# Per-head query norm: squares made on GpSimd, split into F32R high and low parts, and summed on TensorE against an F32R ones operand

A Trainium2 kernel in raw Bass, reviewed for correctness before it was run.

## The reference

~~~python
import jax, jax.numpy as jnp
from jax import lax
import numpy as np
D_MODEL = 1024
BATCH = 1
SEQ = 512
DEPTH = 2
N_META = 16
GRID_W = 64
N_HEADS = 8
N_KV_HEADS = 2
HEAD_DIM = 128
GQA_GROUP = N_HEADS // N_KV_HEADS
ATTN_WIDTH = N_HEADS * HEAD_DIM
KV_WIDTH = N_KV_HEADS * HEAD_DIM
ROT_HALF = HEAD_DIM // 2
ROPE_THETA = 10000.0
Q_BLOCK = 128
F_GROUPS = 4
F_GROUP_DIM = 128
F_WIDTH = F_GROUPS * F_GROUP_DIM
N_BRANCH = 2
IN_WIDTH = 2 * F_WIDTH + 2 * ATTN_WIDTH + 2 * KV_WIDTH + N_BRANCH * D_MODEL
EPS = 1e-6
kernel_name = "hybrid_fnet_axialgqa_gated_encoder"
def rms_norm(x, g):
    xf = x.astype(jnp.float32)
    y = xf * lax.rsqrt(jnp.mean(xf * xf, axis=-1, keepdims=True) + EPS)
    return (y * g.astype(jnp.float32)).astype(x.dtype)
def axial_angles(n_tokens):
    rows = n_tokens // GRID_W
    r = jnp.repeat(jnp.arange(rows, dtype=jnp.float32), GRID_W)
    c = jnp.tile(jnp.arange(GRID_W, dtype=jnp.float32), rows)
    pad = jnp.zeros((N_META,), jnp.float32)
    r = jnp.concatenate([pad, r])
    c = jnp.concatenate([pad, c])
    inv_freq = ROPE_THETA ** (-jnp.arange(0, ROT_HALF, 2, dtype=jnp.float32) / ROT_HALF)
    return r[:, None] * inv_freq[None, :], c[:, None] * inv_freq[None, :]
def rope_1d(x, ang):
    x1, x2 = jnp.split(x, 2, axis=-1)
    c = jnp.cos(ang)[:, None, :].astype(x.dtype)
    s = jnp.sin(ang)[:, None, :].astype(x.dtype)
    return jnp.concatenate([x1 * c - x2 * s, x2 * c + x1 * s], axis=-1)
def axial_rope(x, ang_r, ang_c):
    return jnp.concatenate([rope_1d(x[..., :ROT_HALF], ang_r), rope_1d(x[..., ROT_HALF:], ang_c)], axis=-1)
def attend(qb, k, v):
    scale = HEAD_DIM ** -0.5
    s = jnp.einsum('bqkgd,bskd->bkgqs', qb, k).astype(jnp.float32) * scale
    p = jax.nn.softmax(s, axis=-1).astype(v.dtype)
    return jnp.einsum('bkgqs,bskd->bqkgd', p, v)
def bidirectional_gqa(q, k, v):
    b, s_tot = q.shape[0], q.shape[1]
    n_real = s_tot - N_META
    q = q.reshape(b, s_tot, N_KV_HEADS, GQA_GROUP, HEAD_DIM)
    o_meta = attend(q[:, :N_META], k, v)
    q_real = q[:, N_META:].reshape(b, n_real // Q_BLOCK, Q_BLOCK, N_KV_HEADS, GQA_GROUP, HEAD_DIM)
    q_real = jnp.transpose(q_real, (1, 0, 2, 3, 4, 5))
    o_real = lax.map(lambda qb: attend(qb, k, v), q_real)
    o_real = jnp.transpose(o_real, (1, 0, 2, 3, 4, 5)).reshape(b, n_real, N_KV_HEADS, GQA_GROUP, HEAD_DIM)
    o = jnp.concatenate([o_meta, o_real], axis=1)
    return o.reshape(b, s_tot, ATTN_WIDTH)
def fourier_mix(u, w_mix):
    b, s, _ = u.shape
    uf = u.astype(jnp.float32).reshape(b, s, F_GROUPS, F_GROUP_DIM)
    z = jnp.fft.fft2(uf, axes=(1, 3), norm='ortho').real.astype(u.dtype)
    return jnp.einsum('bsgc,gcd->bsgd', z, w_mix).reshape(b, s, F_WIDTH)
def hybrid_layer(h, g_norm, w_in, b_gate, q_g, k_g, w_fmix, w_fproj, w_aproj, w_out, ang_r, ang_c):
    b, s, _ = h.shape
    xn = rms_norm(h, g_norm)
    proj = xn @ w_in
    p1 = F_WIDTH
    p2 = p1 + F_WIDTH
    p3 = p2 + ATTN_WIDTH
    p4 = p3 + KV_WIDTH
    p5 = p4 + KV_WIDTH
    p6 = p5 + ATTN_WIDTH
    f_val, f_gate, q, k, v, a_gate, gate_logits = jnp.split(proj, [p1, p2, p3, p4, p5, p6], axis=-1)
    y_f = (fourier_mix(f_val, w_fmix) * jax.nn.silu(f_gate)) @ w_fproj
    q = axial_rope(rms_norm(q.reshape(b, s, N_HEADS, HEAD_DIM), q_g), ang_r, ang_c)
    k = axial_rope(rms_norm(k.reshape(b, s, N_KV_HEADS, HEAD_DIM), k_g), ang_r, ang_c)
    v = v.reshape(b, s, N_KV_HEADS, HEAD_DIM)
    o = bidirectional_gqa(q, k, v)
    y_a = (o * jax.nn.silu(a_gate)) @ w_aproj
    gates = jax.nn.sigmoid(gate_logits + b_gate)
    g_f, g_a = jnp.split(gates, 2, axis=-1)
    return h + (g_f * y_f + g_a * y_a) @ w_out
def setup_inputs(seed: int = 0) -> dict:
    key = jax.random.key(seed)
    ks = jax.random.split(key, 12)
    f32 = jnp.float32
    x = jax.random.normal(ks[0], (BATCH, SEQ, D_MODEL), f32)
    meta_tokens = jax.random.normal(ks[1], (N_META, D_MODEL), f32)
    norm_g = 1.0 + 0.02 * jax.random.normal(ks[2], (DEPTH, D_MODEL), f32)
    w_in = jax.random.normal(ks[3], (DEPTH, D_MODEL, IN_WIDTH), f32) * D_MODEL ** -0.5
    b_gate = 0.02 * jax.random.normal(ks[4], (DEPTH, N_BRANCH * D_MODEL), f32)
    q_norm_g = 1.0 + 0.02 * jax.random.normal(ks[5], (DEPTH, HEAD_DIM), f32)
    k_norm_g = 1.0 + 0.02 * jax.random.normal(ks[6], (DEPTH, HEAD_DIM), f32)
    w_fmix = jax.random.normal(ks[7], (DEPTH, F_GROUPS, F_GROUP_DIM, F_GROUP_DIM), f32) * F_GROUP_DIM ** -0.5
    w_fproj = jax.random.normal(ks[8], (DEPTH, F_WIDTH, D_MODEL), f32) * F_WIDTH ** -0.5
    w_aproj = jax.random.normal(ks[9], (DEPTH, ATTN_WIDTH, D_MODEL), f32) * ATTN_WIDTH ** -0.5
    w_out = jax.random.normal(ks[10], (DEPTH, D_MODEL, D_MODEL), f32) * D_MODEL ** -0.5
    return {"x": x, "meta_tokens": meta_tokens, "norm_g": norm_g, "w_in": w_in, "b_gate": b_gate,
            "q_norm_g": q_norm_g, "k_norm_g": k_norm_g, "w_fmix": w_fmix, "w_fproj": w_fproj,
            "w_aproj": w_aproj, "w_out": w_out}
def reference(x, meta_tokens, norm_g, w_in, b_gate, q_norm_g, k_norm_g, w_fmix, w_fproj, w_aproj, w_out):
    b = x.shape[0]
    meta = jnp.broadcast_to(meta_tokens[None].astype(x.dtype), (b, N_META, x.shape[2]))
    h = jnp.concatenate([meta, x], axis=1)
    ang_r, ang_c = axial_angles(x.shape[1])
    for l in range(DEPTH):
        h = hybrid_layer(h, norm_g[l], w_in[l], b_gate[l], q_norm_g[l], k_norm_g[l], w_fmix[l],
                         w_fproj[l], w_aproj[l], w_out[l], ang_r, ang_c)
    return h[:, N_META:]
_drawn_inputs = setup_inputs
def setup_inputs(seed=0):
    import zlib
    import numpy as np
    out = dict(_drawn_inputs(seed))
    spreads = {}
    factors = {'norm_g': 5.81, 'b_gate': 8.0, 'q_norm_g': 8.0, 'k_norm_g': 8.0}
    for name, (base, spread) in spreads.items():
        noise = np.random.default_rng([zlib.crc32(name.encode()), seed]).standard_normal(out[name].shape)
        drawn = base * np.exp(spread * noise) if base else spread * noise
        out[name] = __import__('jax').numpy.asarray(drawn.astype(out[name].dtype))
    for name, factor in factors.items():
        out[name] = (out[name] * factor).astype(out[name].dtype)
    return out
~~~

## The kernel before

This version passed the check below.

Parts that the change does not touch are left out, as marked.

~~~python
from contextlib import ExitStack
import numpy as np
import concourse.bass as bass
from concourse import mybir
F32, F32R = mybir.dt.float32, mybir.dt.float32r
ALU, ACT, AX = mybir.AluOpType, mybir.ActivationFunctionType, mybir.AxisListType
P = 128
D, SEQ, DEPTH, META = 1024, 512, 2, 16
S = SEQ + META
NC = D // P
HALF = S // 2
HEADS, KV, GQA, HD = 8, 2, 4, 128
FG = 4
ROW_TILES = SEQ // P
KCH = 5
TAIL = 4 * P
NT = 88
NP_ = S // NT
EPS = 1e-6
SCALE = HD ** -0.5
QUARTER = 32
FT, FCH = 89, 3
FS = 266
FOLD = S // 2
assert DEPTH == 2
X_PARTS = ((0, 2), (2, 4), (4, NC))
C_FVAL, C_FGATE, C_Q, C_K, C_V = 0, 512, 1024, 2048, 2304
C_AGATE, C_GF, C_GA = 2560, 3584, 4608
T_K0, T_K1, T_Q0, T_V0, T_V1 = range(5)
T_HEAD = 5
T_FG0 = T_HEAD + 14
T_FOUR = T_HEAD + 16
T_MIX = T_FOUR + 7
T_OUT = T_MIX + 4 * NC
TL = T_OUT + NC
U_RMS, U_K0, U_K1, U_V0, U_Q0, U_V1 = range(6)
U_HEAD = 6
U_M0 = U_HEAD + 5 * HEADS
U_CW = U_M0 + KV
U_A = U_CW + 1
UL = U_A + FG
W_RMS, W_K0, W_K1 = range(3)
W_HEAD = 3
W_M0 = W_HEAD + 4 * HEADS
W_F = W_M0 + KV
WL = W_F + FG
O_V0, O_V1 = range(2)
O_HEAD = 2
O_M0 = O_HEAD + 2 * HEADS
O_SW = O_M0 + 2 * KV
O_B = O_SW + 1
OL = O_B + FG
QT_M0 = 4 * HEADS
QTL = QT_M0 + KV
ROPES = 10
R_H, R_K0, R_K1, R_Q0 = range(4)
R_QM = R_Q0 + HEADS
RL = R_QM + 1
Q_COL, M_COL = 8, 12
NORMS = 3
A_M0 = HEADS
ATT = A_M0 + KV
H_FG, H_MIX, HL = HEADS, HEADS + FG, HEADS + FG + 2 * NC
def program(nc, x, meta, norm_g, w_in, b_gate, q_g, k_g, w_fmix, w_fproj, w_aproj, w_out,
            eye, rope, dft_pos, dft_ch, out):
    with ExitStack() as ctx:
        def sb(name, shape, dt=F32):
            return ctx.enter_context(nc.sbuf_tensor(name, shape, dt))
        def ps(name, shape):
            return ctx.enter_context(nc.psum_tensor(name, shape, F32))
        def sem(name):
            return ctx.enter_context(nc.semaphore(name))
# ... lines 73 to 77 left out
        kvz = sb("kvz", [P, 4672], F32R)
        phase = sb("phase", [P, 2 * NC * S], F32R)
        arena = sb("arena", [P, 11 * S])
        rstd = sb("rstd", [P, S])
        rot = sb("rot", [P, 4, S])
        sqsum = sb("sqsum", [P, S])
        fgate = sb("fgate", [P, FG, S])
        ident = sb("ident", [P, P])
        ones = sb("ones", [P, P])
        ngain = sb("ngain", [P, DEPTH + 1, NC])
        bhalf = sb("bhalf", [P, DEPTH, 2 * NC])
        gains = sb("gains", [P, DEPTH, 4])
        ms = sb("ms", [P, 16])
        rs = sb("rs", [P, 16])
        halfneg = sb("halfneg", [P, 16])
        rmax = sb("rmax", [P, 2])
        nbias = sb("nbias", [P, 2])
        rsum = sb("rsum", [P, 2])
        rinv = sb("rinv", [P, 2])
        qm_sq = sb("qm_sq", [P, HEADS, META])
        agm = sb("agm", [P, HEADS, META])
        def region(t, at, *shape):
            n = int(np.prod(shape))
            v = t[:, at:at + n]
# ... lines 102 to 106 left out
        k_hi, k_lo = region(kvz, 0, KV, S), region(kvz, KV * S, KV, S)
        v_hi = region(kvz, 2 * KV * S, KV, KCH, P)
        v_lo = region(kvz, 2 * KV * S + KV * KCH * P, KV, KCH, P)
        z_hi, z_lo = region(kvz, 0, FG, S), region(kvz, FG * S, FG, S)
        m_hi, m_lo = region(phase, 0, NC, S), region(phase, NC * S, NC, S)
        pt_hi, pt_lo = region(phase, 0, 4, 4 * P), region(phase, 2048, 4, 4 * P)
        tail_hi, tail_lo = region(phase, 4096, 4 * P), region(phase, 4608, 4 * P)
        q_hi, q_lo = region(phase, 5120, S), region(phase, 5120 + S, S)
        qm_hi, qm_lo = region(phase, 6176, HEADS, META), region(phase, 6304, HEADS, META)
        xf_hi, xf_lo = region(phase, 0, 2, FT * FCH), region(phase, 534, 2, FT * FCH)
        pq_hi, pq_lo = region(phase, 1068, 2 * FCH, P), region(phase, 1836, 2 * FCH, P)
        cw_hi, cw_lo = region(phase, 2604, 2, FG, P), region(phase, 3628, 2, FG, P)
        ft_hi, ft_lo = region(phase, 4652, 2, FCH, FS), region(phase, 6248, 2, FCH, FS)
        def slot(n, k=1):
            return arena[:, n * S:(n + k) * S]
        prob = slot(0, 2).rearrange("p (a b) -> p a b", a=2)
        rp_sq, ag_raw, ag_th, silu, att = slot(4), slot(7), slot(8), slot(9), slot(10)
        diag = slot(10)
        ropes = [[slot(n) for n in (2, 3, 5, 6)], [fgate[:, n, :] for n in range(4)]]
        v_t = slot(7, 2).rearrange("p (a b) -> p a b", a=2)
        def span(at, n):
            return arena[:, at:at + n]
        fv = slot(0)
# ... lines 130 to 153 left out
        hsq_added = sem("hsq_added")
        turn_full, turn_free = sem("turn_full"), sem("turn_free")
        score_full, score_free = sem("score_full"), sem("score_free")
        mixed_full, mixed_free = sem("mixed_full"), sem("mixed_free")
        rs_ready = sem("rs_ready")
        diag_ready = sem("diag_ready")
        rot_loaded, rot_ready = sem("rot_loaded"), sem("rot_ready")
        swapped = [sem("swapped0"), sem("swapped1")]
        rsq_ready = sem("rsq_ready")
        rope_parts = sem("rope_parts")
        rope_ready = sem("rope_ready")
        rope_hi = sem("rope_hi")
        rope_done = sem("rope_done")
        v_hi_ready = sem("v_hi_ready")
        max_ready, bias_ready = sem("max_ready"), sem("bias_ready")
        rinv_ready, prob_ready = sem("rinv_ready"), sem("prob_ready")
        pt_hi_ready = sem("pt_hi_ready")
        tail_hi_ready = sem("tail_hi_ready")
        tanh_ready = sem("tanh_ready")
# ... lines 173 to 285 left out
        def _(pe):
# ... lines 287 to 294 left out
            def tile(l, T, k0=0, k1=NC, odd=None, hi=x_hi, lo=x_lo, chunks=NC, ahead=None):
                s = slot_of(T, odd)
                if k0 == 0:
                    pe.wait_ge(w_ready, l * TL + T + 3)
                    pe.wait_ge(tile_taken, l * TL + T + 1)
                for k in range(k0, min(k1, chunks)):
                    if ahead is not None:
                        ahead(k)
                    passes([acc[:, s, 0, 0:HALF], acc[:, s, 1, 0:HALF]], w_hi[:, s, k, :], w_lo[:, s, k, :],
                           cols(hi[:, k, :]), cols(lo[:, k, :]), k == 0, k == chunks - 1,
                           tile_done if k == chunks - 1 else None)
            def sum_squares(l, use, src):
                pe.wait_ge(turn_free, l * UL + use + 1)
                for t in range(NP_):
                    i = pe.matmul(turn[0:NT, t:t + 1], src[:, NT * t:NT * (t + 1)], ones[:, 0:1],
                                  start=True, stop=True)
                i.then_inc(turn_full, 1)
            def broadcast(l, n, use):
                pe.wait_ge(diag_ready, l * NORMS + n + 1)
                pe.wait_ge(score_free, l * WL + use + 1)
                for t in range(NP_):
                    c = NT * (t % 3)
                    i = pe.matmul(score[:, t // 3, c:c + NT], ones[0:NT, :],
                                  diag[0:NT, NT * t:NT * (t + 1)], start=True, stop=True)
                i.then_inc(score_full, 1)
            def turn_values(l, kv):
                pe.wait_ge(tile_taken, l * TL + T_V0 + kv + 3)
                pe.wait_ge(turn_free, l * UL + (U_V0, U_V1)[kv] + 1)
                pe.wait_ge(mixed_free, l * OL + O_V0 + kv + 1)
                for c in range(4):
                    i = pe.transpose(turn[:, c * P:(c + 1) * P], v_t[:, kv, c * P:(c + 1) * P], ident[:])
                i.then_inc(turn_full, 1)
                pe.transpose(mixed[0:META, 0:P], v_t[:, kv, TAIL:S], ident[:]).then_inc(mixed_full, 1)
            def q_norm(l, use, unit):
                pe.wait_ge(rsq_ready, l * ROPES + unit + 2)
                pe.wait_ge(turn_free, l * UL + use + 1)
                for t in range(ROW_TILES):
                    i = pe.matmul(turn[:, t:t + 1], rp_sq[:, META + P * t:META + P * (t + 1)], ones[:, 0:1],
                                  start=True, stop=True)
                i.then_inc(turn_full, 1)
            def scores(l, use, qhi, qlo, kv, n):
                pe.wait_ge(score_free, l * WL + use + 1)
                passes([score[0:n, 0, 0:HALF], score[0:n, 1, 0:HALF]], qhi, qlo,
                       cols(k_hi[:, kv, :]), cols(k_lo[:, kv, :]), True, True, score_full)
            def turn_probs(l, q, use, s, n, tail_at, tail_last):
                pe.wait_ge(turn_free, l * UL + use + 1)
                wait_apart(pe, prob_ready, l * QTL + q + 1)
                i = pe.transpose(mixed[0:META, tail_at:tail_at + n], prob[0:n, s, TAIL:S], ident[0:n, 0:n])
                if tail_last:
                    i.then_inc(mixed_full, 1)
                for c in range(4):
                    i = pe.transpose(turn[:, c * n:(c + 1) * n], prob[0:n, s, c * P:(c + 1) * P], ident[0:n, 0:n])
                i.then_inc(turn_full, 1)
            def weigh_values(l, use, last_use, kv, n):
                pe.wait_ge(turn_free, l * UL + last_use + 2)
                pe.wait_ge(mixed_free, l * OL + use + 1)
                for c in range(KCH):
                    rows = P if c < 4 else META
# ... lines 353 to 363 left out
            def head(l, h, kv, last=False):
                A, B = T_HEAD + 2 * h, T_HEAD + 1 + 2 * h
# ... lines 366 to 405 left out
            def positions(l, g):
                pe.wait_ge(score_free, l * WL + W_F + g + 2)
                pe.wait_ge(ft_ready, l + 1)
                for part, (bank, free, full, use) in enumerate(((turn, turn_free, turn_full, l * UL + U_A),
                                                               (mixed, mixed_free, mixed_full, l * OL + O_B))):
                    pe.wait_ge(free, use + g + 1)
                    for c in range(FCH):
                        r = part * FCH + c
# ... lines 414 to 418 left out
            for c in range(NC):
                for n, chunks in enumerate(X_PARTS):
                    if c == chunks[0]:
                        pe.wait_ge(x_loaded[n], 16 * (ROW_TILES + 1))
                if c >= 2:
                    pe.wait_ge(h_ready, by_dve(c - 2))
                if c >= 3:
                    pe.wait_ge(h_ready_odd, (c - 1) // 2)
                main, rest = (score[:, 0, :], score[:, 1, :]) if c % 2 == 0 else (turn, mixed)
                for t in range(ROW_TILES):
                    pe.transpose(main[:, t * P:(t + 1) * P], by_token[:, t, c * P:(c + 1) * P], ident[:])
                pe.transpose(rest[:, 0:META], meta_in[0:META, c * P:(c + 1) * P], ident[0:META, 0:META]
                             ).then_inc(x_turned, 1)
            pe.wait_ge(const_ready, 3)
            with pe.Fori(0, DEPTH) as l:
                def x_chunk(k):
                    pe.wait_ge(x_ready, l * NC + k + 3)
                tile(l, T_K0, ahead=x_chunk)
                pe.wait_ge(h_ready, by_dve(NC - 1))
                pe.wait_ge(h_ready_odd, NC // 2)
                pe.wait_ge(hsq_added, l * NC + NC + 2)
                sum_squares(l, U_RMS, sqsum)
                tile(l, T_K1, 0, 4)
                broadcast(l, 0, W_RMS)
                tile(l, T_K1, 4, NC)
                tile(l, T_Q0, 0, 4)
                pe.wait_ge(rsq_ready, l * ROPES + 2)
                sum_squares(l, U_K0, rp_sq)
                tile(l, T_Q0, 4, NC)
                pe.wait_ge(rsq_ready, l * ROPES + 3)
                sum_squares(l, U_K1, silu)
                tile(l, T_V0, 0, 4)
                broadcast(l, 1, W_K0)
                tile(l, T_V0, 4, NC)
                broadcast(l, 2, W_K1)
                tile(l, T_V1, 0, 5)
                turn_values(l, 0)
                tile(l, T_V1, 5, NC)
                q_norm(l, U_Q0, 2)
                turn_values(l, 1)
                with pe.Fori(0, GQA) as h:
                    head(l, h, 0)
                with pe.Fori(GQA, HEADS - 1) as h:
                    head(l, h, 1)
                head(l, HEADS - 1, 1, True)
                meta_query(l, 0)
                tile(l, T_FOUR, 0, 3)
                meta_query(l, 1)
# ... lines 467 to 474 left out
                pe.wait_ge(ft_loaded, l * 48 + 48)
                pe.wait_ge(turn_free, l * UL + U_CW + 1)
                pe.matmul(turn[:, :], ch_raw[:, 0:P], fm_raw, start=True, stop=True).then_inc(turn_full, 1)
                tile(l, T_FOUR + 1, 2, 3)
                pe.wait_ge(mixed_free, l * OL + O_SW + 1)
                pe.matmul(mixed[:, :], ch_raw[:, P:2 * P], fm_raw, start=True, stop=True).then_inc(mixed_full, 1)
                tile(l, T_FOUR + 1, 3, NC)
                pe.wait_ge(turn_free, l * UL + U_CW + 2)
                pe.wait_ge(mixed_free, l * OL + O_SW + 2)
                channels(l, 0)
# ... lines 485 to 508 left out
                with pe.Fori(0, NC // 2) as j:
                    tile(l, T_OUT + 2 * j, odd=0, hi=m_hi, lo=m_lo,
                         ahead=lambda k: pe.wait_ge(m_done, l * NC + k + 2))
                    tile(l, T_OUT + 1 + 2 * j, odd=1, hi=m_hi, lo=m_lo)
            pe.wait_ge(tile_taken, DEPTH * TL + 2)
            for n in range(2 * ROW_TILES):
                t, half = n // 2, n % 2
                if t >= 2:
                    pe.wait_ge(out_ready_odd if half else out_ready, t - 1)
                for c in range(4):
                    i = pe.transpose(acc[:, t % 2, half, c * P:(c + 1) * P],
# ... lines 520 to 522 left out
        def _(act):
            def split_hi(l, T, odd=None, n=NC):
                s = slot_of(T, odd)
                act.wait_ge(raw_landed[s], 8 * TL * l + 8 * (T - s) + 16)
                act.wait_ge(tile_done, l * TL + T + 1)
                act.activation(w_hi[:, s, 0:n, :], w_raw[:, s, 0:n, :], ACT.Copy).then_inc(w_hi_ready, 1)
            def absorb(n, c, s):
                act.wait_ge(xg_ready, n + 1)
                act.activation(x_hi[:, c, :], xg[:, s, :], ACT.Copy).then_inc(xh_ready, 1)
                act.wait_ge(hsq_added, n + 1)
                act.activation(hsq[:, s, :], h_t[:, c, :], ACT.Square).then_inc(hsq_ready, 1)
            def square(l, T, norm_use, rp=0):
                act.wait_ge(turn_full, l * UL + norm_use + 1)
                act.wait_ge(tile_taken, l * TL + T + 3)
                act.activation(silu if rp else rp_sq, ropes[rp][0], ACT.Square).then_inc(rsq_ready, 1)
            def q_square(l, T, norm_use, h):
                act.wait_ge(tile_taken, l * TL + T + 3)
                act.activation(qm_sq[:, h, :], ropes[0][0][:, 0:META], ACT.Square)
                square(l, T, norm_use)
            def k_hi_part(l, kv):
                act.wait_ge(score_free, l * WL + W_K0 + kv + 2)
                act.activation(k_hi[:, kv, :], ropes[kv][3], ACT.Copy).then_inc(rope_hi, 1)
            def q_hi_part(l, h, unit):
                act.wait_ge(rope_ready, l * ROPES + unit + 2)
                act.activation(qm_hi[:, h, :], ropes[0][2][:, 0:META], ACT.Copy)
                act.activation(q_hi, ropes[0][2], ACT.Copy).then_inc(rope_hi, 1)
            def value_hi(l, kv):
                act.wait_ge(turn_full, l * UL + (U_V0, U_V1)[kv] + 1)
                act.wait_ge(mixed_full, l * OL + O_V0 + kv + 1)
                act.activation(v_hi[0:META, kv, 4, :], mixed[0:META, 0:P], ACT.Copy)
                act.activation(v_hi[:, kv, 0:4, :], turn[:, :].rearrange("p (c d) -> p c d", c=4),
                               ACT.Copy).then_inc(v_hi_ready, 1)
            def exps(l, q, s, n, col, slot_use):
                act.wait_ge(turn_full, l * UL + slot_use + 1)
                act.wait_ge(bias_ready, l * QTL + q + 1)
                act.activation(halves(prob[0:n, s, :]), score[0:n, :, 0:HALF], ACT.Exp, bias=nbias[0:n, s:s + 1],
                               scale=rs[0:n, col:col + 1], accum_out=rsum[0:n, s:s + 1]).then_inc(score_free, 1)
            def probs_hi(l, use, n, at, o):
                act.wait_ge(mixed_full, l * OL + o)
                act.wait_ge(turn_full, l * UL + use + 1)
                act.activation(pt_hi[:, :, at:at + n], turn[:, 0:4 * n].rearrange("p (c q) -> p c q", c=4),
                               ACT.Copy).then_inc(pt_hi_ready, 1)
            def tail_hi_part(l, o, n):
                act.wait_ge(mixed_full, l * OL + o + 1)
                act.activation(tail_hi[0:META, 0:n], mixed[0:META, 0:n], ACT.Copy).then_inc(tail_hi_ready, 1)
            def gate_tanh(l, T, src):
                act.wait_ge(tile_taken, l * TL + T + 3)
                act.activation(ag_th, src, ACT.Tanh, scale=0.5).then_inc(tanh_ready, 1)
            def att_hi_part(l, n, o):
                act.wait_ge(mixed_free, l * OL + o + 2)
                act.activation(place(att_hi, n), made(n), ACT.Copy).then_inc(att_hi_ready, 1)
            def meta_exps(l, kv):
                exps(l, QT_M0 + kv, kv, 4 * META, M_COL + kv, U_M0 - 3 + kv)
            def meta_probs_hi(l, kv):
                probs_hi(l, U_M0 + kv, 4 * META, 0, O_M0 + 2 * kv)
                tail_hi_part(l, O_M0 + 2 * kv, 4 * META)
            def head(l, h, last=False):
                u, o, q = U_HEAD + 5 * h, O_HEAD + 2 * h, 4 * h
                exps(l, q, 0, P, Q_COL, u - 3)
                probs_hi(l, u, P, 0, o)
                exps(l, q + 1, 1, P, Q_COL + 1, u - 2)
                probs_hi(l, u + 1, P, P, o)
                exps(l, q + 2, 0, P, Q_COL + 2, u)
                if not last:
                    q_square(l, T_HEAD + 2 * h, u - 1, h + 1)
                probs_hi(l, u + 2, P, 2 * P, o)
                exps(l, q + 3, 1, P, Q_COL + 3, u + 1)
                split_hi(l, T_HEAD + 2 + 2 * h, odd=1)
                tail_hi_part(l, o, 4 * P)
                probs_hi(l, u + 3, P, 3 * P, o)
                if not last:
                    q_hi_part(l, h + 1, 3 + h)
                gate_tanh(l, T_HEAD + 1 + 2 * h, ag_raw)
                split_hi(l, T_HEAD + 3 + 2 * h, odd=0)
                att_hi_part(l, h, o + 1)
            def fold_hi_part(l, g):
                act.wait_ge(score_full, l * WL + W_F + g)
                act.wait_ge(folded, l * FG + g + 1)
                act.activation(xf_hi, fold, ACT.Copy).then_inc(fold_hi_ready, 1)
            def channels_hi_part(l, g):
                act.wait_ge(mixed_full, l * OL + O_B + g)
                act.wait_ge(score_full, l * WL + W_F + g + 1)
                act.activation(pq_hi[0:FT, :, :].rearrange("p (a c) n -> p a (c n)", a=2), score[0:FT, :, 0:FCH * P],
                               ACT.Copy).then_inc(pq_hi_ready, 1)
            def sines(l, g):
                act.wait_ge(z_hi_ready, l * FG + g + 1)
                act.wait_ge(mixed_full, l * OL + O_B + g + 1)
                act.activation(fb[:, 0:FOLD + 1], mixed[:, 0:FOLD + 1], ACT.Copy).then_inc(mixed_free, 1)
            def z_hi_part(l, g):
                act.wait_ge(z_gated, l * FG + g + 1)
                act.activation(z_hi[:, g, :], fz, ACT.Copy).then_inc(z_hi_ready, 1)
            def gate_of_mix(l, j, b):
                g = ga if b else gf
                act.wait_ge(tile_taken, l * TL + T_MIX + 4 * j + b + 3)
                act.activation(g, g, ACT.Tanh, scale=0.5,
                               bias=bhalf[:, l, bass.ds(NC * b + j, 1)]).then_inc(tanh_ready, 1)
            def mix(l, j):
                T = T_MIX + 4 * j
                split_hi(l, T + 4, odd=0)
                split_hi(l, T + 5, odd=1)
                act.wait_ge(m_ready, l * NC + j + 2)
                act.activation(m_hi[:, j, :], mm, ACT.Copy).then_inc(m_hi_ready, 1)
            for n, g in ((0, q_g), (2, k_g)):
                act.dma_start(gains[:, :, n:n + 1], g.rearrange("l (p o) -> p l o", o=1)).then_inc(param_in, 16)
# ... lines 627 to 631 left out
            for c in range(NC):
                if c % 2 == 0:
                    act.wait_ge(x_turned, c + 2)
                    act.activation(h_t[:, c + 1, META:S], turn[:, 0:SEQ], ACT.Copy).then_inc(h_ready_odd, 1)
                absorb(c, c, c % 2)
                if c == 3 or c == NC - 1:
                    split_hi(0, T_K0 + c // 4)
            with act.Fori(0, DEPTH) as l:
                split_hi(l, T_Q0)
                square(l, T_K0, U_RMS)
                split_hi(l, T_V0)
                square(l, T_K1, U_RMS, 1)
                split_hi(l, T_V1)
                q_square(l, T_Q0, U_K0, 0)
                k_hi_part(l, 0)
                split_hi(l, T_HEAD)
                q_hi_part(l, 0, 2)
                k_hi_part(l, 1)
                value_hi(l, 0)
                split_hi(l, T_HEAD + 1)
                value_hi(l, 1)
                with act.Fori(0, HEADS - 1) as h:
                    head(l, h)
# ... lines 655 to 663 left out
                fold_hi_part(l, 0)
                act.wait_ge(turn_full, l * UL + U_CW + 1)
                act.activation(cw_hi[:, 0], turn[:, :].rearrange("p (g c) -> p g c", g=FG),
                               ACT.Copy).then_inc(ft_hi_ready, 1)
                act.wait_ge(mixed_full, l * OL + O_SW + 1)
                act.activation(cw_hi[:, 1], mixed[:, :].rearrange("p (g c) -> p g c", g=FG),
                               ACT.Copy).then_inc(ft_hi_ready, 1)
                act.wait_ge(ft_loaded, l * 48 + 48)
                act.activation(ft_hi[0:FT], ft_raw[0:FT, :].rearrange("p (a b c) -> p a b c", a=2, b=FCH),
                               ACT.Copy).then_inc(ft_hi_ready, 1)
                split_hi(l, T_FOUR + 3)
                channels_hi_part(l, 0)
# ... lines 676 to 706 left out
            for t in range(ROW_TILES):
                act.wait_ge(out_turned, 2 * t + 2)
                act.activation(by_token[:, t, D // 2:D], acc[:, t % 2, 1, :], ACT.Copy).then_inc(out_ready_odd, 1)
        @block.vector
        def _(dve):
            def split_lo(l, T, odd=None, n=NC):
                s = slot_of(T, odd)
                dve.wait_ge(w_hi_ready, l * TL + T + 1)
                dve.tensor_tensor(w_lo[:, s, 0:n, :], w_raw[:, s, 0:n, :], w_hi[:, s, 0:n, :].bitcast(F32),
                                  ALU.subtract).then_inc(w_ready, 1)
            def result(s):
                return acc[:, s, :, 0:HALF]
            def take(l, T, dst, odd=None):
                dve.wait_ge(tile_done, l * TL + T + 3)
                dve.tensor_tensor(halves(dst), result(slot_of(T, odd)), halves(rstd[:]), ALU.mult
                                  ).then_inc(tile_taken, 1)
            def take_rope(l, T, unit, odd=None, rp=0):
                if not rp:
                    dve.wait_ge(rsq_ready, l * ROPES + unit + 1)
                    dve.wait_ge(rope_ready, l * ROPES + unit + 1)
                take(l, T, ropes[rp][0], odd)
            def absorb(n, gain_l, c, s):
                dve.wait_ge(x_ready, n + 1)
                dve.tensor_scalar(xg[:, s, :], h_t[:, c, :], ngain[:, gain_l, bass.ds(c, 1)], None,
                                  ALU.mult).then_inc(xg_ready, 1)
            def mean_squares(l, use, r, rows, at, n, scale, eps):
                dve.wait_ge(rs_ready, l * RL + r + 1)
                dve.wait_ge(turn_full, l * UL + use + 1)
                dve.tensor_scalar(ms[0:rows, at:at + n], turn[0:rows, 0:n], scale, eps, ALU.mult, ALU.add
                                  ).then_inc(turn_free, 1)
            def diagonals(l, r, n):
                dve.wait_ge(rs_ready, l * RL + r + 2)
                for t in range(NP_):
                    i = dve.tensor_scalar(diag[0:NT, NT * t:NT * (t + 1)], ident[0:NT, 0:NT], rs[0:NT, t:t + 1],
                                          None, ALU.mult)
                i.then_inc(diag_ready, 1)
            def rotate_cos(l, unit, table, T, rp=0, split=None):
                if split is not None:
                    dve.wait_ge(rope_done, l * ROPES + split + 1)
                dve.wait_ge(tile_taken, l * TL + T + 3)
                dve.tensor_tensor(ropes[rp][2], ropes[rp][0], rot[:, table, :], ALU.mult).then_inc(rope_parts, 1)
            def rotate_sin(l, unit, table, before, rp=0):
                dve.wait_ge(swapped[rp], 64 * before + 64)
                dve.tensor_tensor(ropes[rp][3], ropes[rp][1], rot[:, table + 1, :], ALU.mult).then_inc(rope_parts, 1)
                dve.wait_ge(rope_parts, l * 2 * ROPES + 2 * unit + 2)
                dve.tensor_tensor(ropes[rp][2], ropes[rp][2], ropes[rp][3], ALU.add).then_inc(rope_ready, 1)
            def rotate(l, unit, table, before, T, rp=0, split=None):
                rotate_cos(l, unit, table, T, rp, split)
                rotate_sin(l, unit, table, before, rp)
# ... lines 756 to 787 left out
            def silus(l, T, h):
                dve.wait_ge(tile_taken, l * TL + T + 3)
                dve.wait_ge(tanh_ready, l * HL + h + 1)
                dve.scalar_tensor_tensor(agm[:, h, :], ag_th[:, 0:META], 1.0, ag_raw[:, 0:META], ALU.add, ALU.mult)
                dve.scalar_tensor_tensor(silu, ag_th, 1.0, ag_raw, ALU.add, ALU.mult).then_inc(silu_ready, 1)
            def output(l, n, o, dst, src, gate):
                dve.wait_ge(att_done, l * ATT + n + 1)
                dve.wait_ge(mixed_full, l * OL + o + 1)
                dve.scalar_tensor_tensor(dst, src, 0.5, gate, ALU.mult, ALU.mult).then_inc(mixed_free, 1)
            def head(l, h, last=False):
                w, o, q = W_HEAD + 4 * h, O_HEAD + 2 * h, 4 * h
# ... lines 799 to 816 left out
                    rotate_cos(l, 3 + h, 0, A, split=3 + h)
                tail_lo_part(l, h, 4 * P)
                probs_lo(l, q + 3, P, 3 * P)
                if not last:
                    rotate_sin(l, 3 + h, 0, l * (ROPES - 1) + h + 2)
                take(l, B, ag_raw, odd=0)
                if last:
                    mean_squares(l, U_HEAD + 5 * h + 4, R_QM, 4 * META, M_COL, KV, 1.0, HD * EPS)
                else:
                    mean_squares(l, U_HEAD + 5 * h + 4, r + 1, P, Q_COL, ROW_TILES, 1.0, HD * EPS)
                split_lo(l, A + 2, odd=1)
                silus(l, B, h)
                dve.wait_ge(silu_ready, l * HEADS + h + 1)
                output(l, h, o + 1, att[:, META:S], mixed[:, :], silu[:, META:S])
            def meta_probs_lo(l, kv):
                probs_lo(l, QT_M0 + kv, 4 * META, 0)
                tail_lo_part(l, A_M0 + kv, 4 * META)
            def meta_output(l, kv):
                output(l, A_M0 + kv, O_M0 + 2 * kv + 1, att[:, 0:4 * META], mixed[:, 0:4 * META],
                       flat(agm[:, 4 * kv:4 * kv + 4, :]))
            def fourier_gate(l, T, g):
                dve.wait_ge(tile_taken, l * TL + T + 3)
                dve.wait_ge(tanh_ready, l * HL + H_FG + g + 1)
                dve.scalar_tensor_tensor(fgate[:, g, :], ag_th, 1.0, fgate[:, g, :], ALU.add, ALU.mult
# ... lines 841 to 844 left out
            def fold_group(l, g, T):
                take(l, T, fv, odd=1)
                dve.wait_ge(tile_taken, l * TL + T + 3)
                dve.wait_ge(fold_ready, l * FG + g + 1)
                dve.tensor_copy(fold[:, 0, 0:FOLD + 1:FOLD], fv[:, 0:FOLD + 1:FOLD])
# ... lines 850 to 857 left out
            def unfold(l, g):
                dve.wait_ge(z_ready, l * FG + g + 1)
                dve.wait_ge(turn_full, l * UL + U_A + g + 1)
                dve.wait_ge(mixed_free, l * OL + O_B + g + 2)
                dve.tensor_tensor(fz[:, 0:FOLD + 1], turn[:, 0:FOLD + 1], fb[:, 0:FOLD + 1], ALU.subtract)
                dve.tensor_tensor(fz[:, S - 1:FOLD:-1], turn[:, 1:FOLD], fb[:, 1:FOLD], ALU.add).then_inc(turn_free, 1)
                dve.wait_ge(turn_free, l * UL + U_A + g + 2)
                dve.wait_ge(fgate_ready, l * FG + g + 1)
                dve.scalar_tensor_tensor(fz, fz, 0.5, fgate[:, g, :], ALU.mult, ALU.mult).then_inc(z_gated, 1)
            def gated(l, j, b):
                T = T_MIX + 4 * j
                g, y = (gf, yf) if b else (ga, ya)
                dve.wait_ge(m_ready, l * NC + j + 1)
                dve.wait_ge(tanh_ready, l * HL + H_MIX + 2 * j + 2)
                dve.wait_ge(tile_done, l * TL + T + b + 5)
                dve.scalar_tensor_tensor(halves(y), halves(g), 1.0, result(b), ALU.add, ALU.mult
                                         ).then_inc(tile_taken, 1)
                split_lo(l, T + 4 + b, odd=b)
            for s, n in ((w_ready, 2), (tile_taken, 2), (turn_free, 1), (score_free, 1), (mixed_free, 1)):
                dve.sem_inc(s, n)
            dve.memset(ones[:], 1.0).then_inc(const_ready, 1)
            dve.memset(halfneg[:], -0.5).then_inc(const_ready, 1)
            dve.memset(ngain[:, DEPTH, :], 0.0).then_inc(const_ready, 1)
            def init_sums(c):
                dve.wait_ge(hsq_ready, c + 1)
                if c == 0:
                    dve.tensor_copy(sqsum[:], hsq[:, 0, :]).then_inc(hsq_added, 1)
                else:
                    dve.wait_ge(hsq_added, c + 2)
                    dve.tensor_tensor(sqsum[:], sqsum[:], hsq[:, c % 2, :], ALU.add).then_inc(hsq_added, 1)
            dve.wait_ge(gain_in, 16)
            for c in range(NC):
                main, rest = (score[:, 0, :], score[:, 1, :]) if c % 2 == 0 else (turn, mixed)
# ... lines 891 to 905 left out
            dve.wait_ge(bias_in, 16)
            dve.tensor_scalar(bhalf[:], bhalf[:], 0.5, None, ALU.mult).then_inc(const_ready, 1)
            with dve.Fori(0, DEPTH) as l:
                mean_squares(l, U_RMS, R_H, NT, 0, NP_, 1.0 / D, EPS)
# ... lines 910 to 984 left out
                with dve.Fori(1, NC) as j:
                    T = T_MIX + 4 * j
# ... lines 987 to 1006 left out
        def _(pool):
            def minus(dst, a, hi, done):
                pool.tensor_tensor(dst, a, hi.bitcast(F32), ALU.subtract).then_inc(done, 1)
            def x_lo_part(n, c, s):
                pool.wait_ge(xh_ready, n + 1)
                minus(x_lo[:, c, :], xg[:, s, :], x_hi[:, c, :], x_ready)
            def absorb(n, c, s, first):
# ... lines 1014 to 1017 left out
                else:
                    pool.wait_ge(hsq_added, n + 2)
                    pool.tensor_tensor(sqsum[:], sqsum[:], hsq[:, s, :], ALU.add).then_inc(hsq_added, 1)
            def power(l, use, rows, at, n, exps_at=None):
                pool.wait_ge(turn_free, l * UL + use + 2)
                if exps_at is not None:
                    pool.wait_ge(score_free, l * WL + exps_at + 2)
# ... lines 1025 to 1028 left out
                minus(k_lo[:, kv, :], ropes[kv][3], k_hi[:, kv, :], rope_done)
            def q_lo_part(l, h, n):
                pool.wait_ge(rope_hi, l * ROPES + n + 1)
                src = ropes[0][2]
                pool.tensor_tensor(qm_lo[:, h, :], src[:, 0:META], qm_hi[:, h, :].bitcast(F32), ALU.subtract)
                minus(q_lo, src, q_hi, rope_done)
            def att_lo_part(l, n):
                pool.wait_ge(att_hi_ready, l * ATT + n + 1)
                minus(place(att_lo, n), made(n), place(att_hi, n), att_done)
            def head(l, h, last=False):
                if last:
                    power(l, U_HEAD + 5 * h + 4, 4 * META, M_COL, KV)
                else:
                    q_lo_part(l, h + 1, 3 + h)
                    power(l, U_HEAD + 5 * h + 4, P, Q_COL, ROW_TILES, W_HEAD + 4 * h + 3)
                att_lo_part(l, h)
            for s, n in ((x_ready, 2), (hsq_added, 2), (rs_ready, 1), (rsq_ready, 1), (rope_ready, 1), (rope_done, 1),
                         (att_done, 1), (fold_ready, 1), (z_ready, 1), (m_ready, 1), (m_done, 1)):
                pool.sem_inc(s, n)
            pool.wait_ge(const_ready, 3)
            pool.dma_start(ngain[:, 0:DEPTH, :], norm_g.rearrange("l (c p) -> p l c", p=P)).then_inc(gain_in, 16)
            pool.dma_start(bhalf[:], b_gate.rearrange("l (c p) -> p l c", p=P)).then_inc(bias_in, 16)
# ... lines 1051 to 1086 left out
PARAMS = 10
# ... lines 1088 to 1108 left out
INPUTS = ["x", "meta_tokens", "norm_g", "w_in", "b_gate", "q_norm_g", "k_norm_g", "w_fmix", "w_fproj", "w_aproj",
          "w_out"]
def kernel(**inputs):
# ... lines 1112 to 1116 left out
    args = [nc.dram_tensor(n, a.shape, mybir.dt.from_np(a.dtype), kind="ExternalInput").ap()
            for n, a in arrays.items()]
    out = nc.dram_tensor("out", (1, SEQ, D), F32, kind="ExternalOutput").ap()
# ... lines 1120 to 1124 left out
~~~

## The change

For the seven queries prepared inside the head loop, the change replaces the plain fp32 sum-of-squares matmul with two F32R matmuls, low part then high part, accumulated against a two-column vector of ones. GpSimd now squares the query and forms the low part, and ScalarE only rounds out the high part and squares the sixteen meta columns. The first query of each layer keeps the fp32 route. The aim is to take slow fp32 matmuls off TensorE and a full-width activation dependency off the middle of ScalarE's head sequence.

~~~diff
--- before.py
+++ after.py
@@ -83,8 +83,9 @@
         sqsum = sb("sqsum", [P, S])
         fgate = sb("fgate", [P, FG, S])
         ident = sb("ident", [P, P])
         ones = sb("ones", [P, P])
+        ones_r = sb("ones_r", [P, 2], F32R)
         ngain = sb("ngain", [P, DEPTH + 1, NC])
         bhalf = sb("bhalf", [P, DEPTH, 2 * NC])
         gains = sb("gains", [P, DEPTH, 4])
         ms = sb("ms", [P, 16])
@@ -112,8 +113,9 @@
         pt_hi, pt_lo = region(phase, 0, 4, 4 * P), region(phase, 2048, 4, 4 * P)
         tail_hi, tail_lo = region(phase, 4096, 4 * P), region(phase, 4608, 4 * P)
         q_hi, q_lo = region(phase, 5120, S), region(phase, 5120 + S, S)
         qm_hi, qm_lo = region(phase, 6176, HEADS, META), region(phase, 6304, HEADS, META)
+        sq_hi, sq_lo = region(phase, 6432, S), region(phase, 6432 + S, S)
         xf_hi, xf_lo = region(phase, 0, 2, FT * FCH), region(phase, 534, 2, FT * FCH)
         pq_hi, pq_lo = region(phase, 1068, 2 * FCH, P), region(phase, 1836, 2 * FCH, P)
         cw_hi, cw_lo = region(phase, 2604, 2, FG, P), region(phase, 3628, 2, FG, P)
         ft_hi, ft_lo = region(phase, 4652, 2, FCH, FS), region(phase, 6248, 2, FCH, FS)
@@ -159,8 +161,9 @@
         diag_ready = sem("diag_ready")
         rot_loaded, rot_ready = sem("rot_loaded"), sem("rot_ready")
         swapped = [sem("swapped0"), sem("swapped1")]
         rsq_ready = sem("rsq_ready")
+        sq_made, sq_hi_ready = sem("sq_made"), sem("sq_hi_ready")
         rope_parts = sem("rope_parts")
         rope_ready = sem("rope_ready")
         rope_hi = sem("rope_hi")
         rope_done = sem("rope_done")
@@ -324,14 +327,18 @@
                 for c in range(4):
                     i = pe.transpose(turn[:, c * P:(c + 1) * P], v_t[:, kv, c * P:(c + 1) * P], ident[:])
                 i.then_inc(turn_full, 1)
                 pe.transpose(mixed[0:META, 0:P], v_t[:, kv, TAIL:S], ident[:]).then_inc(mixed_full, 1)
-            def q_norm(l, use, unit):
+            def q_norm(l, use, unit, split=True):
                 pe.wait_ge(rsq_ready, l * ROPES + unit + 2)
                 pe.wait_ge(turn_free, l * UL + use + 1)
                 for t in range(ROW_TILES):
-                    i = pe.matmul(turn[:, t:t + 1], rp_sq[:, META + P * t:META + P * (t + 1)], ones[:, 0:1],
-                                  start=True, stop=True)
+                    a = slice(META + P * t, META + P * (t + 1))
+                    if split:
+                        pe.matmul(turn[:, 2 * t:2 * t + 2], sq_lo[:, a], ones_r[:], start=True, stop=False)
+                        i = pe.matmul(turn[:, 2 * t:2 * t + 2], sq_hi[:, a], ones_r[:], start=False, stop=True)
+                    else:
+                        i = pe.matmul(turn[:, t:t + 1], rp_sq[:, a], ones[:, 0:1], start=True, stop=True)
                 i.then_inc(turn_full, 1)
             def scores(l, use, qhi, qlo, kv, n):
                 pe.wait_ge(score_free, l * WL + use + 1)
                 passes([score[0:n, 0, 0:HALF], score[0:n, 1, 0:HALF]], qhi, qlo,
@@ -428,9 +435,9 @@
                 for t in range(ROW_TILES):
                     pe.transpose(main[:, t * P:(t + 1) * P], by_token[:, t, c * P:(c + 1) * P], ident[:])
                 pe.transpose(rest[:, 0:META], meta_in[0:META, c * P:(c + 1) * P], ident[0:META, 0:META]
                              ).then_inc(x_turned, 1)
-            pe.wait_ge(const_ready, 3)
+            pe.wait_ge(const_ready, 4)
             with pe.Fori(0, DEPTH) as l:
                 def x_chunk(k):
                     pe.wait_ge(x_ready, l * NC + k + 3)
                 tile(l, T_K0, ahead=x_chunk)
@@ -453,9 +460,9 @@
                 broadcast(l, 2, W_K1)
                 tile(l, T_V1, 0, 5)
                 turn_values(l, 0)
                 tile(l, T_V1, 5, NC)
-                q_norm(l, U_Q0, 2)
+                q_norm(l, U_Q0, 2, split=False)
                 turn_values(l, 1)
                 with pe.Fori(0, GQA) as h:
                     head(l, h, 0)
                 with pe.Fori(GQA, HEADS - 1) as h:
@@ -534,12 +541,15 @@
             def square(l, T, norm_use, rp=0):
                 act.wait_ge(turn_full, l * UL + norm_use + 1)
                 act.wait_ge(tile_taken, l * TL + T + 3)
                 act.activation(silu if rp else rp_sq, ropes[rp][0], ACT.Square).then_inc(rsq_ready, 1)
-            def q_square(l, T, norm_use, h):
+            def meta_square(l, T, h):
                 act.wait_ge(tile_taken, l * TL + T + 3)
                 act.activation(qm_sq[:, h, :], ropes[0][0][:, 0:META], ACT.Square)
-                square(l, T, norm_use)
+            def square_hi_part(l, h, norm_use):
+                act.wait_ge(turn_full, l * UL + norm_use + 1)
+                act.wait_ge(sq_made, l * (HEADS - 1) + h)
+                act.activation(sq_hi, rp_sq, ACT.Copy).then_inc(sq_hi_ready, 1)
             def k_hi_part(l, kv):
                 act.wait_ge(score_free, l * WL + W_K0 + kv + 2)
                 act.activation(k_hi[:, kv, :], ropes[kv][3], ACT.Copy).then_inc(rope_hi, 1)
             def q_hi_part(l, h, unit):
@@ -583,11 +593,13 @@
                 exps(l, q + 1, 1, P, Q_COL + 1, u - 2)
                 probs_hi(l, u + 1, P, P, o)
                 exps(l, q + 2, 0, P, Q_COL + 2, u)
                 if not last:
-                    q_square(l, T_HEAD + 2 * h, u - 1, h + 1)
+                    meta_square(l, T_HEAD + 2 * h, h + 1)
                 probs_hi(l, u + 2, P, 2 * P, o)
                 exps(l, q + 3, 1, P, Q_COL + 3, u + 1)
+                if not last:
+                    square_hi_part(l, h + 1, u - 1)
                 split_hi(l, T_HEAD + 2 + 2 * h, odd=1)
                 tail_hi_part(l, o, 4 * P)
                 probs_hi(l, u + 3, P, 3 * P, o)
                 if not last:
@@ -641,9 +653,10 @@
                 square(l, T_K0, U_RMS)
                 split_hi(l, T_V0)
                 square(l, T_K1, U_RMS, 1)
                 split_hi(l, T_V1)
-                q_square(l, T_Q0, U_K0, 0)
+                meta_square(l, T_Q0, 0)
+                square(l, T_Q0, U_K0)
                 k_hi_part(l, 0)
                 split_hi(l, T_HEAD)
                 q_hi_part(l, 0, 2)
                 k_hi_part(l, 1)
@@ -728,12 +741,12 @@
             def absorb(n, gain_l, c, s):
                 dve.wait_ge(x_ready, n + 1)
                 dve.tensor_scalar(xg[:, s, :], h_t[:, c, :], ngain[:, gain_l, bass.ds(c, 1)], None,
                                   ALU.mult).then_inc(xg_ready, 1)
-            def mean_squares(l, use, r, rows, at, n, scale, eps):
+            def mean_squares(l, use, r, rows, at, n, scale, eps, step=1):
                 dve.wait_ge(rs_ready, l * RL + r + 1)
                 dve.wait_ge(turn_full, l * UL + use + 1)
-                dve.tensor_scalar(ms[0:rows, at:at + n], turn[0:rows, 0:n], scale, eps, ALU.mult, ALU.add
+                dve.tensor_scalar(ms[0:rows, at:at + n], turn[0:rows, 0:step * n:step], scale, eps, ALU.mult, ALU.add
                                   ).then_inc(turn_free, 1)
             def diagonals(l, r, n):
                 dve.wait_ge(rs_ready, l * RL + r + 2)
                 for t in range(NP_):
@@ -822,9 +835,9 @@
                 take(l, B, ag_raw, odd=0)
                 if last:
                     mean_squares(l, U_HEAD + 5 * h + 4, R_QM, 4 * META, M_COL, KV, 1.0, HD * EPS)
                 else:
-                    mean_squares(l, U_HEAD + 5 * h + 4, r + 1, P, Q_COL, ROW_TILES, 1.0, HD * EPS)
+                    mean_squares(l, U_HEAD + 5 * h + 4, r + 1, P, Q_COL, ROW_TILES, 1.0, HD * EPS, 2)
                 split_lo(l, A + 2, odd=1)
                 silus(l, B, h)
                 dve.wait_ge(silu_ready, l * HEADS + h + 1)
                 output(l, h, o + 1, att[:, META:S], mixed[:, :], silu[:, META:S])
@@ -877,8 +890,10 @@
                 dve.sem_inc(s, n)
             dve.memset(ones[:], 1.0).then_inc(const_ready, 1)
             dve.memset(halfneg[:], -0.5).then_inc(const_ready, 1)
             dve.memset(ngain[:, DEPTH, :], 0.0).then_inc(const_ready, 1)
+            dve.wait_ge(const_ready, 3)
+            dve.tensor_copy(ones_r[:], ones[:, 0:2]).then_inc(const_ready, 1)
             def init_sums(c):
                 dve.wait_ge(hsq_ready, c + 1)
                 if c == 0:
                     dve.tensor_copy(sqsum[:], hsq[:, 0, :]).then_inc(hsq_added, 1)
@@ -1034,9 +1049,17 @@
                 minus(q_lo, src, q_hi, rope_done)
             def att_lo_part(l, n):
                 pool.wait_ge(att_hi_ready, l * ATT + n + 1)
                 minus(place(att_lo, n), made(n), place(att_hi, n), att_done)
+            def square(l, h):
+                pool.wait_ge(tile_taken, l * TL + T_HEAD + 2 * h + 1)
+                pool.tensor_tensor(rp_sq, ropes[0][0], ropes[0][0], ALU.mult).then_inc(sq_made, 1)
+                pool.wait_ge(sq_made, l * (HEADS - 1) + h)
+                pool.wait_ge(sq_hi_ready, l * (HEADS - 1) + h)
+                minus(sq_lo, rp_sq, sq_hi, rsq_ready)
             def head(l, h, last=False):
+                if not last:
+                    square(l, h + 1)
                 if last:
                     power(l, U_HEAD + 5 * h + 4, 4 * META, M_COL, KV)
                 else:
                     q_lo_part(l, h + 1, 3 + h)
~~~

## The check

The check is the build for the chip, then a run in the instruction-level simulator with its race detector on. The run must end, and the outputs must be finite and agree with the reference within bounds. The ways it can end:

A. it passes
B. a data race: two accesses to the same memory (SBUF, PSUM or DRAM) that nothing orders, a PSUM bank conflict among them
C. a semaphore race: a wait that different increments can meet, or an increment or clear that is not ordered with a wait and can change what the wait sees
D. deadlock or hang: instructions wait on each other for ever, whether the build finds the cycle, the simulator stops, or the run times out
E. NaN or inf turns up in an output or on the way
F. wrong values: finite, but they differ from the reference by more than the check allows
G. a read of memory that was never written or still holds another tile's data, or an access out of bounds
H. the build refuses the kernel: no space, an operand or instruction that the hardware rules do not allow, or a check of the builder such as low-precision accumulation
I. the chip stops the program with an error

## The review, before the run

**Placement of the new buffers.** `sq_hi, sq_lo` occupy `phase` columns 6432 to 7488, out of 8448. During the heads, the other views of `phase` shown end at 6432, where `qm_lo` (6304 + 128) stops.
- The range overlaps `ft_lo` (6248 to 7844) and `m_lo`. The previous layer's `m_lo` reads come before the `turn_full` wait in `square_hi_part`.
- `ft_hi` is written after ScalarE waits for `U_CW`, which is later than the last split norm. `ft_lo` needs `ft_hi` first.
- `ones_r` adds 8 bytes per partition. The visible tensors plus plausible hidden ones come to about 203 KiB of roughly 208 KiB.

**`rsq_ready` counts.** It is seeded with 1. ScalarE adds three per layer (K0, K1, Q0) and GpSimd adds seven, which is 10 = `ROPES`.
- `q_norm` for unit 3+h waits for `l*10+h+5`, which is 1+3+(h+1).
- The two producers are ordered. GpSimd increments only after `sq_hi_ready`, which follows ScalarE's Q0 increment. ScalarE's next-layer increment follows TensorE work that already waited on GpSimd's last one.

**`sq_made` and `sq_hi_ready`.** Both start at 0 and gain seven per layer. Every wait is `l * (HEADS - 1) + h` with h from 1 to 7, so each names its own increment.

**`tile_taken` in the GpSimd `square`.** With argument h+1 it waits for `T_HEAD + 2h + 3`, the value after tile `T_HEAD + 2h` is taken. This equals the wait in `meta_square`.

**`ropes[0][0]` reuse.** `take_rope` waits on `rsq_ready`. For a query squared on GpSimd, that increment follows GpSimd's square and, through `sq_hi_ready`, ScalarE's `meta_square`, so both readers are finished.

**`rp_sq` reuse.**
- The first GpSimd write comes after TensorE's fp32 Q0 norm, because `T_HEAD` is computed after it on TensorE and then taken.
- Later writes follow ScalarE's copy through `sq_hi_ready`. They follow GpSimd's own subtraction through `rsq_ready`, then `take_rope`, then `tile_taken`.
- Read after write on GpSimd is covered by its own `sq_made` wait.

**`sq_hi`/`sq_lo` reuse.** ScalarE waits `turn_full` for use u-1, the previous head's norm, before overwriting `sq_hi`. GpSimd writes `sq_lo` only after that.

**Deadlock.** `square_hi_part` sits after `exps(l, q + 3, ...)`.
- TensorE's norm takes turn use u+4. It therefore comes after the fourth probability transpose, which itself needs that exp. Before `att_hi_part` in the same head, ScalarE waits for nothing TensorE issues after the norm.
- GpSimd's square needs only tile A, for which ScalarE already waits earlier in `meta_square`.
- GpSimd blocking until `sq_hi_ready` delays nothing needed earlier. Its next job, `q_lo_part`, waits for a later `rope_hi`.

**PSUM.** Each pair of columns is started by the low part and finished by the high part before the next pair starts. The Trainium skill's PSUM page says a starting matmul clears written-bits, not data, over the bank. Completed columns 0 to 2t-1 therefore survive, and no two groups are open together. DVE reads `turn[:, 0:8:2]`, four duplicated sums at 0, 2, 4 and 6. Q0, the K norms and the meta norm keep step 1, matching their one-column layout.

**Legality and numerics.** Both matmul operands are F32R and are written by engine instructions with F32R outputs. The moving count is even. Ones are exact, so low plus high loses almost nothing.

**Least trust: `const_ready`.** The copy into `ones_r` becomes increment 4 and the `bhalf` scaling moves to 5.
- TensorE's wait was raised to 4, and the increments shown are all in DVE order. GpSimd's wait at 3 still covers the memsets.
- A wait at 4 in the omitted code would now be met before `bhalf` is ready. However, the reader `gate_of_mix` also waits for a mix-stage `tile_taken`, which DVE increments long after scaling `bhalf`, so the read stays ordered.

The omitted load of the Fourier tables may reuse slot 4 of the arena. Any order that covered TensorE's old read of `rp_sq` also covers the new readers, which finish before the norm.

Chances: A 86%, B 4%, C 2%, D 2%, E 0.5%, F 2%, G 1%, H 2%, I 0.5%.

Forecast: A

## The result

The version passed the check.

## Which parts matter

Each of these was run through the same check:

- the change without its part at lines 332 to 457 (from `i = pe.matmul(turn[:, t:t + 1], rp_sq[:, META + P * t:META + P * (t + `) of the kernel before: gave wrong values ("output 0 (1, 512, 1024): relative error 2.908e-01 (under 2e-2 is asked for); farthest at (0, 403, 628): -90.97933959960938 for -7.610687255859375")
- the change without its part at lines 826 to 1039 (from `mean_squares(l, U_HEAD + 5 * h + 4, r + 1, P, Q_COL, ROW_TILES, 1.0, H`) of the kernel before: deadlocked ("DeadlockException: Deadlock detected! / simulate(): machine quiescent with 8 timeline(s) still parked — deadlock: /   core 0 I-220: parked on SemWait { wait: SyncWait { sync_type: semaphore, id: 114, ant_name: Some("w_ready"), wait_mode: sem_ge_reg, wait_value: None, wait_reg: Some("SP_tmp_217") }, receive_overhead_ns: 0 }")

## Why

The check passed. Two runs with a part left out show that leaving either the TensorE part or the DVE/GpSimd part out of the change breaks it.

**PSUM layout.** The split norm writes chunk t as two equal columns, `turn[:, 2 * t:2 * t + 2]`. DVE reads one of each pair through `turn[0:rows, 0:step * n:step]`, which with n = 4 and step 2 gives columns 0, 2, 4 and 6.

Without the part at lines 332 to 457, TensorE goes back to columns 0 to 3 while DVE still steps by 2. By the code, chunk 0 is then right, chunk 1 gets chunk 2's sum, and chunks 2 and 3 get whatever `turn` held in columns 4 and 6. That was a finite failure, relative error 2.908e-01. The worst element, token 403, lies in chunk 3.

**The new producer.** ScalarE's head runs the fourth `exps` and then `square_hi_part`. That waits at `act.wait_ge(sq_made, l * (HEADS - 1) + h)`, which is 1 in the first trip of layer 0. The only increment is GpSimd's multiply in `square`, called first in its `head`.

Without lines 826 to 1039 that call is gone and `sq_made` stays at 0. ScalarE should stop there, and TensorE's `q_norm`, which needs `rsq_ready`, should stop after it. The run deadlocked. The one printed waiter, on `w_ready`, is downstream by this reading; the message does not name ScalarE.

**Counts.**
- `rsq_ready` starts at 1 and gains three from ScalarE and seven from GpSimd per layer, which is `ROPES`. For unit 3+h the wait is 10l+h+5, equal to 1+10l+3+(h+1).
- `sq_made` and `sq_hi_ready` each gain seven per layer, matching `l * (HEADS - 1) + h`.
- One increment too few would park a waiter. One too many could let a stale square through (not run).

**Reuse.**
- `ropes[0][0]` is retaken only after `rsq_ready`. For a query squared on GpSimd, that increment follows GpSimd's square and, through `sq_hi_ready`, ScalarE's `meta_square`.
- `sq_hi` is rewritten only after the `turn_full` wait in `square_hi_part`, and `sq_lo` only after that through `sq_hi_ready`. That wait repeats an order ScalarE already has: `probs_hi(l, u, P, 0, o)`, earlier in the same head, waits for `turn_full` one count higher.
- GpSimd reads its own square after `pool.wait_ge(sq_made, ...)`. The Trainium skill's GPSIMD page says Pool instructions in program order do not synchronise the eight cores. Here each core would reread its own partitions, but the wait removes the question.

**Accumulation order.** Each pair is started by `sq_lo` and finished by `sq_hi` before the next pair starts. By the Trainium skill's PSUM page, a starting matmul clears the written-bits of the whole bank. Four starts followed by four finishes would lose three of the low parts (not run).

**`const_ready`.** `ones_r` is ready at 4, and TensorE waits for 4. A wait left at 3 could let TensorE run ahead of the copy as far as this semaphore is concerned (not run on its own).

**Not settled.** Each left-out run removed several lines at once, so neither isolates one line. Waits on `const_ready` in the lines left out, and slot 4's later use, are covered only by the pass.

## On a chip

The simulator pass leaves open how closely the chip's F32R matmul keeps the low-plus-high sum; nothing shown measures that. The pairwise start and finish in one bank agrees with the trn2 written-bit rule given above, but this kernel was not run on a chip.

## The review in hindsight

The forecast of A was right. The deciding steps were the deadlock paragraph and the PSUM paragraph. They placed GpSimd's square ahead of ScalarE's wait, and matched four duplicated sums "at 0, 2, 4 and 6" to the stepped read. The two left-out runs failed in ways that fit those two joints, one with wrong values and one in a deadlock.

There is one small flaw. The review says ScalarE waits "`turn_full` for use u-1, the previous head's norm". In the first head u is 6, so u-1 is 5, which is `U_V1`, the second value transpose and not a norm. The conclusion still holds: TensorE issues that transpose after the Q0 norm and after all of the previous layer's reads.

It gave its least trust to `const_ready`. No run tested that place on its own, so the choice is neither confirmed nor refuted.

## What to carry to other kernels

When a matmul's output layout changes, check the reader's stride in the same pass: the mismatch here gave finite wrong values and no error. When work moves to another engine, count the new semaphore's increments against every wait, because a missing producer can show up as a deadlock whose printed waiter may be far from the cause. For accumulation pairs that share a PSUM bank, finish each pair before starting the next, since a start clears the written-bits of the whole bank in the quadrants it writes.
